# A change to a kernel

A Trainium2 kernel in raw Bass. Each change is traced through the code before it is run; then its result is given, and at the end why.

## The inputs

From the reference program:

~~~python
D_MODEL = 1024
BATCH = 1
SEQ = 512
DEPTH = 2
CHUNK = 64
N_MIXERS = 2
HEAD_SIZE = 64
N_HEADS = D_MODEL // HEAD_SIZE
D_FF = 4 * D_MODEL
CONV_WIDTH = 3
D_DECAY_LORA = 64
D_AAA_LORA = 64
D_MV_LORA = 32
D_GATE_LORA = 160
N_CONV_LAYERS = (DEPTH + 1) // 2
N_RWKV_LAYERS = DEPTH // 2
N_VRES = max(N_RWKV_LAYERS - 1, 0)
N_MOD = 6
NORM_EPS = 1e-6
GN_EPS = 64e-5
N_A_LAYERS = DEPTH // 2
N_B_LAYERS = DEPTH - N_A_LAYERS
GDN_HEADS = 8
GDN_DK = 128
GDN_DV = 128
GDN_KDIM = GDN_HEADS * GDN_DK
GDN_VDIM = GDN_HEADS * GDN_DV
QKV_DIM = 2 * GDN_KDIM + GDN_VDIM
GDN_PROJ_DIM = QKV_DIM + GDN_VDIM + 2 * GDN_HEADS
CONV_WIDTH_2 = 4
SB_HEADS = 8
SB_DH = D_MODEL // SB_HEADS
SB_DIM = SB_HEADS * SB_DH
Q_BLOCK = 128
D_FF_2 = -(-8 * D_MODEL // (3 * 256)) * 256
EPS = 1e-6
_drawn_inputs = setup_inputs
def setup_inputs(seed=0):
    out = dict(first_inputs(seed))
    for name, value in second_inputs(seed + 1).items():
        if name != "x":
            out[name + "_2"] = value
    return out
def setup_inputs(seed=0):
    import zlib
    import numpy as np
    out = dict(_drawn_inputs(seed))
    spreads = {}
    factors = {'rw_w1': 8.0,
     'rw_w2': 8.0,
     'rw_a0': 7.363,
     'rw_a1': 7.137,
     'rw_a2': 7.176,
     'rw_k_k': 2.97,
     'rw_ln_w': 7.011,
     'rw_ln_b': 8.0,
     'attn_norm_2': 5.245,
     'ffn_norm_2': 5.213,
     'gdn_o_gain_2': 8.0,
     'kv_norm_2': 24.507,
     'k_gain_2': 24.186,
     'sb_q_gain_2': 23.656}
    for name, (base, spread) in spreads.items():
        noise = np.random.default_rng([zlib.crc32(name.encode()), seed]).standard_normal(out[name].shape)
        drawn = base * np.exp(spread * noise) if base else spread * noise
        out[name] = __import__('jax').numpy.asarray(drawn.astype(out[name].dtype))
    for name, factor in factors.items():
        out[name] = (out[name] * factor).astype(out[name].dtype)
    return out
~~~

## The kernel

This version passes the check below. Parts that the changes do not touch are left out, as marked.

~~~python
from contextlib import ExitStack
import numpy as np
import concourse.bass as bass
from concourse import mybir
from concourse.alu_op_type import AluOpType as ALU
F32 = mybir.dt.float32
F32R = mybir.dt.float32r
ACT = mybir.ActivationFunctionType
SCRATCH = 4096
P = 128
T = 512
KT = 8
# ... lines 13 to 15 left out
    at = 0
# ... lines 17 to 51 left out
STREAM = {
    "cin": (12, 8, 256), "cout": (4, 8, 256), "m1": (32, 8, 256), "m2": (32, 16, 128),
    "lwa": (1, 8, 256), "lg": (1, 8, 160), "rkv": (12, 8, 256), "wo": (4, 8, 256),
    "gab": (1, 8, 128), "gin": (16, 8, 256), "gout": (4, 8, 256), "kv": (8, 8, 256), "sq": (4, 8, 256),
    "so": (4, 8, 256), "gu": (44, 8, 256), "dn": (32, 11, 128), "ada": (48, 4, 512),
}
def order():
# ... lines 59 to 77 left out
    add("wo", 0, 4)
# ... lines 79 to 81 left out
    add("gout", 0, 4)
    ffn(0)
    add("sq", 0, 4)
    add("kv", 0, 8)
    add("so", 0, 4)
# ... lines 87 to 91 left out
    def up(self, *step):
        self.n += 1
        if not self.final and step in self.value:
            raise ValueError(f"{self.handle.name} {step} counted twice")
        if self.final and self.value.get(step) != self.n:
            raise ValueError(f"{self.handle.name} {step} counted otherwise")
        self.value[step] = self.n
        return self.handle, 1
    def at(self, *step):
        return self.handle, (self.value[step] if self.final else 1)
class Ring:
# ... lines 103 to 105 left out
    def use(self, key, tally, *step, hold=False):
# ... lines 107 to 114 left out
        self.turn[key] = (i, self.last[i], tally)
        self.last[i] = (tally, step)
# ... lines 117 to 120 left out
    def free(self, key):
        _, last, tally = self.turn[key]
        return last[0].at(*last[1]) if last else (tally.handle, 0)
class Nothing:
    def then_inc(self, sem, n):
        return self
# ... lines 127 to 133 left out
    def wait_ge(self, sem, value):
        pass
# ... lines 136 to 138 left out
    def wait_ge(self, sem, value):
        if self.reached.get(sem.name, 0) < value:
            self.reached[sem.name] = value
            self.e.wait_ge(sem, value)
# ... lines 143 to 160 left out
def build(nc, x, cols, tab, w, lo2, out):
    ctx = ExitStack()
    with ctx:
        at = [SCRATCH + 128]
# ... lines 165 to 212 left out
            return ctx.enter_context(nc.semaphore(name))
        s_x, s_cols, s_tab = semaphore("s_x"), semaphore("s_cols"), semaphore("s_tab")
        s_st = [semaphore(f"s_st{i}") for i in range(3)]
        s_ad = [[semaphore(f"s_ad{d}{i}") for i in range(8)] for d in range(2)]
        s_lo, s_g2, s_gt, s_out = semaphore("s_lo"), semaphore("s_g2"), semaphore("s_gt"), semaphore("s_out")
        tallies = []
        def tally(name):
            tallies.append(Tally(semaphore(name)))
            return tallies[-1]
        mm, mod_mm, norm_mm = tally("dense_summed"), tally("mod_summed"), tally("norm_summed")
        scan_mm, gdn_mm, att_mm = tally("scan_summed"), tally("gdn_summed"), tally("att_summed")
        hi, half, out_act = tally("weight_high"), tally("input_high"), tally("out_activated")
# ... lines 225 to 230 stand in the diff
        sumsq, scan_pool, gdn_pool = tally("squares_added"), tally("scan_pool"), tally("gdn_pool")
        sched = order()
        chunk = [pos for pos, (name, _) in enumerate(sched) if name != "ada"]
        number = {sched[pos]: j for j, pos in enumerate(chunk)}
        def shape(j):
            return STREAM[sched[chunk[j]][0]]
        def runs(name, a, n):
            return [number[name, i] for i in range(a, a + n)]
        J = {"conv_in": runs("cin", 0, 12), "conv_out": runs("cout", 0, 4), "r": runs("rkv", 0, 4),
             "k": runs("rkv", 4, 4), "v": runs("rkv", 8, 4), "wo": runs("wo", 0, 4), "ab": runs("gab", 0, 1),
             "gout": runs("gout", 0, 4), "kk": runs("kv", 0, 4), "vv": runs("kv", 4, 4), "qq": runs("sq", 0, 4),
             "so": runs("so", 0, 4), "lora": runs("lwa", 0, 1) + runs("lg", 0, 1)}
# ... lines 243 to 260 left out
        take, flush, pending, done = {}, {}, [], [3]
# ... lines 262 to 266 left out
        def plan_upto(key, j):
            take[key] = []
            while j < len(chunk) and done[0] <= chunk[j]:
                name, i = sched[done[0]]
                take[key].append(done[0])
                done[0] += 1
                if name == "ada" and i % 2:
                    pending.append(i // 2)
        def plan_take(j):
            plan_columns(("take", j))
            stop = number["rkv", 11] if j <= number["rkv", 11] else len(chunk)
            if number["kv", 4] <= j <= number["kv", 7]:
                stop = number["so", 1]
# ... lines 280 to 285 stand in the diff
            name, i = sched[pos]
            _, kt, c = STREAM[name]
            if pos >= 3:
                before, b = sched[pos - 3]
# ... lines 290 to 296 stand in the diff
            _, kt, c = shape(j)
            n = kt * c
            e.wait_ge(*(scaled.at("rest") if sched[pos][0] == "lwa" else landed(pos)))
            if j >= 3:
                e.wait_ge(*mm.at(*spent[j - 3]))
            e.activation(WH[:, j % 3, 0:n], ST[:, pos % 3, 0:n], ACT.Copy).then_inc(*hi.up(j))
        def vector_low(e, j, part=0, parts=1):
            pos = chunk[j]
            _, kt, c = shape(j)
            n = kt * c
            cut = slice(n * part // parts, n * (part + 1) // parts)
            e.wait_ge(*hi.at(j))
# ... lines 309 to 315 stand in the diff
                    scalar_high(e, number[sched[pos]])
        def vector_take(e, key):
            vector_columns(e, key)
            for pos in take[key]:
                name, i = sched[pos]
                if name == "ada":
                    vector_sums(e, pos, i)
                else:
                    if name == "lwa":
                        vector_scale(e, pos)
                    vector_low(e, number[sched[pos]])
        def vector_scale(e, pos):
            tile = ST[:, pos % 3, :].rearrange("p (k c) -> p k c", k=KT)
# ... lines 329 to 483 left out
        def plan_split(tag):
            for k in range(KT):
                tmp.use(("split", tag, k), norm_vec, tag, "lo", k)
        def vector_split(e, tag, gcol, bcol, of=None, ks=range(KT)):
            def low(k):
                e.wait_ge(*half.at(tag, k))
                t = tmp.tile(("split", tag, k))
                if bcol:
                    e.scalar_tensor_tensor(out=HL[:, k, :], in0=t, scalar=bcol(k), in1=HH[:, k, :].bitcast(F32),
                                           op0=ALU.add, op1=ALU.subtract).then_inc(*norm_vec.up(tag, "lo", k))
                else:
                    e.tensor_tensor(HL[:, k, :], t, HH[:, k, :].bitcast(F32),
                                    ALU.subtract).then_inc(*norm_vec.up(tag, "lo", k))
# ... lines 497 to 519 left out
        def split_low(tag):
            return lambda k: norm_vec.at(tag, "lo", k)
        def tensor_group(e, tag, n, group, k, H, L, high, low):
# ... lines 523 to 534 left out
                e.matmul(ps[:, :], wl[:, k, cs], H[:, k, :], start=False, stop=False)
            if n == 0:
                e.wait_ge(*low(k))
            for m in group:
                ps, cs = big.tile((tag, m)), slice(P * (m - first), P * (m - first) + P)
                o = e.matmul(ps[:, :], wh[:, k, cs], L[:, k, :], start=False, stop=(k == kt - 1))
                if k == kt - 1:
                    o.then_inc(*mm.up(tag, m))
                elif tag in ("r", "k", "gout", "so", "qq") and m == 7:
                    o.then_inc(*took.up(tag, k))
        def tensor_dense(e, tag, H, L, high, low, after=None, hooked=True, begun=(0,), amid=None, first=0):
            for n, j in enumerate(J[tag]):
                if n < first:
# ... lines 548 to 554 stand in the diff
                        if amid and n == 0 and k == kt - 1:
                            amid()
                        tensor_group(e, tag, n, group, k, H, L, high, low)
                    if after and hooked:
                        for m in group:
                            after(m)
        def plan_residual(tag, squares):
            for n, j in enumerate(J[tag]):
                plan_take(j)
                per = shape(j)[2] // P
                for m in range(n * per, n * per + per):
                    big.use((tag, m), res, tag, m)
                    for t in squares_of(squares) if squares and m else ():
                        plan_square(t, m)
        def vector_residual(e, tag, gcol, layer, which, then=None):
            for m, ks in residual_turns(tag, then):
                if m % (8 // len(J[tag])) == 0:
                    vector_take(e, ("take", J[tag][m * len(J[tag]) // 8]))
# ... lines 573 to 584 left out
        def vector_low_input(e, tag, k):
            e.wait_ge(*half.at(tag, k))
            e.scalar_tensor_tensor(out=HL[:, k, :], in0=X[:, k, :], scalar=UNSCALED[tag](k),
                                   in1=HH[:, k, :].bitcast(F32), op0=ALU.mult,
                                   op1=ALU.subtract).then_inc(*norm_vec.up(tag, "lo", k))
        UNSCALED = {"ffn0": lambda k: col("ffn_norm", k), "ffn1": lambda k: col("ffn_norm", 8 + k),
                    "kv": lambda k: col("kv_norm", k), "attn1": lambda k: col("attn_norm", 8 + k)}
        def residual_turns(tag, then):
            for m in range(8):
                if not then:
                    yield m, ((), ())
                elif tag in ("gout", "so"):
# ... lines 597 to 599 left out
        def scalar_residual(e, tag, squares, then=None, before=None):
            for m, ks in residual_turns(tag, then):
# ... lines 602 to 609 left out
                for k in ks[1]:
                    scalar_high_input(e, then, k, mm.at(*before) if before else mm.at(tag, 7))
# ... lines 612 to 619 left out
        def plan_conv():
# ... lines 621 to 626 left out
            for n, j in enumerate(J["conv_in"]):
                plan_take(j)
                for m in (2 * n, 2 * n + 1):
                    if m % 6 in (0, 2):
                        big.use(("conv_in", m), out_act, "conv_in", m)
                        tmp.use(("gate", m), out_vec, "u", m + 1)
                    elif m % 6 in (1, 3):
                        big.use(("conv_in", m), out_vec, "u", m)
                    else:
                        big.use(("conv_in", m), out_vec, "y", m)
            plan_need("conv_out", 0, 2)
            plan_residual("conv_out", "mlp0")
        def conv_high(k):
            return out_act.at("conv_hi", k)
        def conv_low(k):
            return out_vec.at("conv_lo", k)
        def tensor_conv(e):
            e.wait_ge(s_tab, 16)
            e.wait_ge(*sml.free(("rms", "conv")))
            for k in range(KT):
                e.wait_ge(*square.at("conv", k))
                e.matmul(sml.tile(("rms", "conv"))[:, :], tb("ones"), tmp.tile(("square", "conv", k)) if k else ACC[:, :],
                         start=(k == 0), stop=(k == KT - 1)).then_inc(*norm_mm.up("conv", k))
# ... lines 650 to 656 stand in the diff
            for k in range(4, KT):
                for n in (0, 1):
                    tensor_group(e, "conv_in", n, [2 * n, 2 * n + 1], k, HH, HL, high, low)
            tensor_dense(e, "conv_in", HH, HL, high, low, first=2)
            tensor_columns(e, ("need", "conv_out"))
            tensor_dense(e, "conv_out", GH, GL, conv_high, conv_low)
        def scalar_conv(e):
            e.wait_ge(s_cols, 16)
            e.activation(SM[:, 0:8], CC[:, 0:8], ACT.Silu).then_inc(*norm_act.up("silu"))
            e.wait_ge(s_x, 16)
            for k in range(KT):
                scalar_square(e, "conv", k)
# ... lines 669 to 674 left out
            for n, j in enumerate(J["conv_in"]):
                scalar_take(e, ("take", j))
                for m in (2 * n, 2 * n + 1):
                    k = 2 * (m // 6) + m % 2
                    if m % 6 in (0, 2):
                        e.wait_ge(*mm.at("conv_in", m))
                        e.wait_ge(*tmp.free(("gate", m)))
                        e.activation(tmp.tile(("gate", m)), big.tile(("conv_in", m))[:, :],
                                     ACT.Copy).then_inc(*out_act.up("conv_in", m))
# ... lines 684 to 707 left out
        def vector_conv(e):
            e.wait_ge(*norm_act.at("silu"))
            for d, half_ in enumerate(("first half", "second half")):
# ... lines 711 to 714 left out
                vector_low(e, 2 * d)
# ... lines 716 to 724 left out
                if d == 0:
                    vector_low(e, 1)
            for n, j in enumerate(J["conv_in"]):
                vector_take(e, ("take", j))
                for m in (2 * n, 2 * n + 1):
                    ps = big.tile(("conv_in", m))
                    f = m % 2 if m % 6 > 3 else m % 6 // 2
                    k = 2 * (m // 6) + f
                    e.wait_ge(*mm.at("conv_in", m))
                    if m % 6 in (1, 3):
                        e.wait_ge(*out_act.at("conv_in", m - 1))
# ... lines 736 to 777 left out
        def scalar_up(e, tag, before):
            for n, j in enumerate(J[tag]):
                scalar_take(e, ("take", j))
                for m in (2 * n, 2 * n + 1):
# ... lines 782 to 788 left out
                    e.wait_ge(*mm.at(*before))
                    e.activation(GH[:, m, :], t, ACT.Identity).then_inc(*out_act.up(tag, "high", m))
        def vector_up(e, tag):
            for n, j in enumerate(J[tag]):
                vector_take(e, ("take", j))
# ... lines 794 to 810 left out
        def scalar_mlp(e, a, before, then):
# ... lines 812 to 814 left out
            scalar_split(e, f"mlp{a}", lambda k: modcol(a, 3, k), before)
            for g in range(2):
                scalar_up(e, f"up{a}{g}", (f"down{a}0", 7) if g else before)
# ... lines 818 to 840 left out
        def scalar_gate(e, tag, before, norm):
            for n, j in enumerate(J[tag]):
# ... lines 843 to 849 left out
                e.wait_ge(*mm.at(*before))
                e.activation(GH[:, n, :], t, ACT.Identity).then_inc(*out_act.up(tag, "high", n))
        def vector_gate(e, tag, norm):
            for n, j in enumerate(J[tag]):
                vector_take(e, ("take", j))
# ... lines 855 to 881 left out
        def scalar_swiglu(e, a, before, squares, then):
            for g in range(2):
                scalar_gate(e, f"gu{a}{g}", (f"dn{a}0", 7) if g else before, None if g else f"ffn{a}")
# ... lines 885 to 904 left out
        def plan_mix(tag):
            for k in range(KT):
                tmp.use(("split", "mix" + tag, k), norm_vec, "mix" + tag, "lo", k)
# ... lines 908 to 919 left out
                plan_mix(tag)
                for n, j in enumerate(J[tag]):
                    plan_take(j)
                    for m in (2 * n, 2 * n + 1):
                        big.use((tag, m), out_act, tag, m)
            return ahead(plan_pre)
        def ahead(pre):
            begun = {("pre", 0): pre(0)}
            for _ in range(AHEAD):
                next(begun["pre", 0])
            return begun
        def tensor_lora(e):
# ... lines 932 to 938 stand in the diff
                for part, w_ in enumerate((wh, wl)):
                    for c0, t0 in ((0, 1), (P, 0)):
                        e.matmul(ps[:, :], w_[:, k, c0:c0 + P], PH[:, k, t0:t0 + T],
                                 start=(k == 0 and part == 0 and c0 == 0), stop=False)
                e.wait_ge(*norm_vec.at("h", "lo", k))
                for c0, t0 in ((0, 1), (P, 0)):
                    o = e.matmul(ps[:, :], wh[:, k, c0:c0 + P], PL[:, k, t0:t0 + T], start=False,
                                 stop=(k == KT - 1 and c0 == P))
                o.then_inc(*(took.up("h", k) if k < KT - 1 else mm.up("lora", 0)))
# ... lines 948 to 954 stand in the diff
                e.wait_ge(*half.at("mixG", k))
                for i, c0 in ((2, 0), (3, 32)):
                    ps = big.tile(("lora", i))
                    e.matmul(ps[:, :], wh[:, k, c0:c0 + P], HH[:, k, :], start=(k == 0), stop=False)
                    e.matmul(ps[:, :], wl[:, k, c0:c0 + P], HH[:, k, :], start=False, stop=False)
                e.wait_ge(*norm_vec.at("mixG", "lo", k))
                for i, c0 in ((2, 0), (3, 32)):
                    o = e.matmul(big.tile(("lora", i))[:, :], wh[:, k, c0:c0 + P], HL[:, k, :], start=False,
                                 stop=(k == KT - 1))
                    if k == KT - 1:
                        o.then_inc(*mm.up("lora", i))
                if k < KT - 1:
# ... lines 967 to 970 left out
            tensor_columns(e, ("take", J["lora"][0]))
# ... lines 972 to 1013 left out
        def vector_mix(e, tag, n):
            def low(k):
# ... lines 1016 to 1018 left out
                e.tensor_tensor(HL[:, k, :], tmp.tile(("split", "mix" + tag, k)), HH[:, k, :].bitcast(F32),
                                ALU.subtract).then_inc(*norm_vec.up("mix" + tag, "lo", k))
# ... lines 1021 to 1029 left out
        def vector_projections(e):
# ... lines 1031 to 1034 left out
            def low(k):
                e.wait_ge(*half.at("h", k))
                e.tensor_tensor(PL[:, k, :], HT[:, k, :], PH[:, k, :].bitcast(F32),
                                ALU.subtract).then_inc(*norm_vec.up("h", "lo", k))
# ... lines 1039 to 1046 left out
            vector_take(e, ("take", J["lora"][0]))
            pre = vector_pre(e, 0)
            for tag, n in (("r", 0), ("k", 2), ("v", 3)):
                vector_mix(e, tag, n)
                if tag == "r":
                    vector_take(e, ("take", J["lora"][1]))
                for j in J[tag]:
                    vector_take(e, ("take", j))
# ... lines 1055 to 1068 left out
        wo0 = sched.index(("wo", 0))
        st0, j0 = wo0 % 3, number["wo", 0] % 3
# ... lines 1071 to 1110 left out
        def rwkv_order():
# ... lines 1112 to 1121 left out
            for n, at_ in ((0, 1), (0, 2), (0, 3), (0, 4), (1, 15), (2, 16), (2, 17)):
                out.insert(len(out) - POST + at_, ("wo", n))
# ... lines 1124 to 1190 left out
        def plan_wo(n):
            if n < 2:
                plan_upto(("early", n), J["wo"][n])
# ... lines 1194 to 1202 left out
        def plan_rwkv(begun):
            in_turn(RWKV, {"pre": plan_pre, "inv": plan_inv, "post": plan_post, "wo": plan_wo}, begun)
            plan_need("wo", 1, 2)
            plan_residual("wo", "mlp1")
# ... lines 1207 to 1256 left out
                o = e.matmul(prep_b.tile(("at", m))[rows(hh), 64 * c:64 * c + 64], RI[b][rows(hh), c, 128:192],
                             tb("idk", rows(hh)), start=True, stop=True)
# ... lines 1259 to 1290 left out
        def scalar_pre(e, m):
# ... lines 1292 to 1309 left out
            else:
                e.wait_ge(*norm_vec.at("mixv", "lo", 7))
# ... lines 1312 to 1323 left out
            e.activation(RH[b][:, :, 64:128], h64(prep_b.tile(("at", m))[:, :]),
                         ACT.Copy).then_inc(*scan_act.up("at", m))
# ... lines 1326 to 1340 left out
        def vector_pre(e, m):
# ... lines 1342 to 1347 left out
            e.tensor_scalar(T6, KK[:, m, :], col("k_k", m), None, ALU.mult).then_inc(*scan_vec.up("kk", m))
# ... lines 1349 to 1403 left out
            e.tensor_tensor(TT[b][:, :, :], BG[b][:, :, 128:192], over(tb2("up"), 8),
                            ALU.mult).then_inc(*scan_vec.up("t00", m))
# ... lines 1406 to 1414 left out
        def pool_pre(e, m):
# ... lines 1416 to 1422 left out
            e.wait_ge(*scan_vec.at("kk", m))
# ... lines 1424 to 1630 left out
            e.wait_ge(*scan_mm.at("yt", m))
            e.wait_ge(*scan_vec.at("bonus", m))
            e.wait_ge(*scan_pool.at("k", m))
            e.scalar_tensor_tensor(out=y, in0=prep_b.tile(("yt", m))[:, :], scalar=col("ln_w", m), in1=RR[:, m, :],
                                   op0=ALU.mult, op1=ALU.add).then_inc(*scan_vec.up("z", m))
            e.wait_ge(*scan_vec.at("z", m))
            e.wait_ge(*scan_act.at("go", m))
            e.scalar_tensor_tensor(out=y, in0=y, scalar=col("ln_b", m), in1=VV[:, m, :], op0=ALU.add,
                                   op1=ALU.mult).then_inc(*scan_vec.up("gated", m))
            yield
            e.wait_ge(*scan_act.at("high", m))
            e.tensor_tensor(HL[:, m, :], y, HH[:, m, :].bitcast(F32), ALU.subtract).then_inc(*scan_vec.up("low", m))
            yield
# ... lines 1644 to 1650 stand in the diff
            for k in range(3, 7):
                tensor_group(e, "wo", 0, [0, 1], k, HH, HL, scan_high, scan_low)
            yield
        def scalar_wo(e, n):
            if n == 0:
                e.wait_ge(*scan_mm.at("y0", 6))
            else:
                e.wait_ge(*scan_mm.at("y0", 7))
            if n < 2:
                scalar_take(e, ("early", n))
            for _ in range(4):
                yield
        def vector_wo(e, n):
            if n == 0:
                for part in range(4):
                    vector_low(e, J["wo"][0], part, 4)
# ... lines 1667 to 1671 left out
        def tensor_rwkv(e):
            begun = tensor_projections(e)
            e.wait_ge(*out_act.at("v", 7))
            in_turn(RWKV, {"pre": lambda m: tensor_pre(e, m), "inv": lambda m: tensor_inv(e, m),
                           "post": lambda m: tensor_post(e, m), "wo": lambda n: tensor_wo(e, n)}, begun)
            tensor_columns(e, ("need", "wo"))
            tensor_dense(e, "wo", HH, HL, scan_high, scan_low, begun=(7,))
        def scalar_rwkv(e):
            begun = scalar_projections(e)
            e.wait_ge(*mm.at("v", 7))
            in_turn(RWKV, {"pre": lambda m: scalar_pre(e, m), "inv": lambda m: scalar_inv(e, m),
                           "post": lambda m: scalar_post(e, m), "wo": lambda n: scalar_wo(e, n)}, begun)
            scalar_residual(e, "wo", "mlp1")
        def vector_rwkv(e):
# ... lines 1686 to 1688 left out
            in_turn(RWKV, {"pre": lambda m: vector_pre(e, m), "inv": lambda m: vector_inv(e, m),
                           "post": lambda m: vector_post(e, m), "wo": lambda n: vector_wo(e, n)}, begun)
            vector_low(e, J["wo"][1])
            vector_columns(e, ("need", "wo"))
            vector_residual(e, "wo", lambda m: modcol(1, 2, m), 1, 2)
        def pool_rwkv(e):
# ... lines 1695 to 1707 left out
            in_turn(RWKV, {"pre": lambda m: pool_pre(e, m), "inv": lambda m: iter(()), "post": lambda m: iter(()),
                           "wo": lambda m: iter(())}, begun)
# ... lines 1710 to 1722 left out
        SETS = []
# ... lines 1724 to 1749 left out
        def gdn_order():
            ahead_ = [("project", h) for h in range(8) for _ in range(GDN_PROJECT)]
            out, ahead_ = ahead_[:24], ahead_[24:]
            for h in range(9):
                for i in range(GDN_FRONT):
# ... lines 1755 to 1764 left out
                    if h == 8:
                        if i % 2 == 0 and i < 14:
                            out.append(("split", i // 2))
                        if i > 2 and i % 4 != 1:
                            out.append(("gout", 0))
# ... lines 1770 to 1775 left out
        def vector_settle(e, key):
            for j, part in settled[key]:
                vector_low(e, j, part, 2)
        def plan_weights(h, n):
# ... lines 1780 to 1783 left out
            due.extend((number[sched[pos]], part) for pos in take["take", j] for part in range(2))
# ... lines 1785 to 1840 left out
        def plan_gout(_):
# ... lines 1842 to 1844 left out
            for m in (2, 3):
                gdn_b.use(("gout", m), res, "gout", m, hold=True)
            while True:
                yield
        def plan_gdn():
# ... lines 1850 to 1854 left out
            big.use(("ab", 0), gdn_vec, "u")
            tmp.use(("dt",), gdn_vec, "decay cum")
            plan_rms("final")
            sml.use(("gc",), gdn_vec, "columns")
            sml.use(("betas",), gdn_vec, "betas")
            in_turn(GDN, {"project": plan_project, "head": plan_head, "low": plan_low, "split": no_steps,
                          "take": plan_weights_late, "gout": plan_gout})
            plan_settle("gdn", len(due))
            plan_residual("gout", "ffn0")
        def tensor_project(e, h):
            for n, j in enumerate(J[f"gin{h}"]):
                if h == 0:
                    tensor_columns(e, ("take", j))
# ... lines 1868 to 1874 stand in the diff
                        for part, (a, b) in enumerate(((wh, HH), (wl, HH), (wh, HL))):
                            o = e.matmul(ps[:, :], a[:, k, c0:c0 + P], b[:, k, :], start=(k == 0 and part == 0),
                                         stop=(k == KT - 1 and part == 2))
                        if k == KT - 1:
                            o.then_inc(*mm.up(f"gin{h}", r))
                        yield
        def scalar_project(e, h):
            for n, j in enumerate(J[f"gin{h}"]):
                if h == 0:
                    scalar_take(e, ("take", j))
                for r in (2 * n, 2 * n + 1):
                    for k in range(KT - 1):
                        yield
# ... lines 1888 to 1906 left out
            tensor_columns(e, ("take", J[f"gin{key[0]}"][key[1]]))
# ... lines 1908 to 1920 left out
        def tensor_sums(e, h, r):
            sq = SETS[h % 2][("e", "w")[r]]
            e.wait_ge(*gdn_b.free(("sums", h)))
            e.wait_ge(*gdn_act.at("square", h, r))
            for c2 in range(4):
                o = e.matmul(gdn_b.tile(("sums", h))[:, 4 * r + c2:4 * r + c2 + 1], sq[:, P * c2:P * c2 + P],
# ... lines 1927 to 2179 left out
            e.tensor_tensor(TTh[:, :, :], AL[:, :, 64:128], bc(tg2("up")), ALU.mult).then_inc(*gdn_vec.up("t00", h))
# ... lines 2181 to 2256 left out
                            ALU.mult).then_inc(*gdn_pool.up("masked", h))
            yield
            e.wait_ge(*gdn_vec.at("t00", h))
            e.tensor_tensor(TTh[:, :, :], TTh[:, :, :], bc(tb("idk")), ALU.add).then_inc(*gdn_pool.up("t0", h))
            yield
        def out_high(k):
            return half.at("o", k)
        def out_low(k):
            return norm_vec.at("o", "lo", k)
        def tensor_gout(e):
            e.wait_ge(*gdn_act.at("raw", 7, 3))
            e.wait_ge(*gdn_b.free(("gout", 2)))
# ... lines 2269 to 2275 stand in the diff
            project = tensor_project(e, 0)
            tensor_rms(e, "attn0", EX)
            tensor_dense(e, "ab", HH, HL, split_high("attn0"), split_low("attn0"))
            tensor_rms(e, "final")
            in_turn(GDN[:24], {"project": lambda h: project})
            ps = sml.tile(("gc",))
            e.wait_ge(*gdn_vec.at("decay cum"))
            e.wait_ge(*gdn_act.at("beta"))
            e.wait_ge(*sml.free(("gc",)))
            e.wait_ge(*sml.free(("betas",)))
            for c in range(4):
                e.transpose(sml.tile(("betas",))[:, 8 * c:8 * c + 8], GG[32:40, P * c:P * c + P],
# ... lines 2288 to 2295 left out
            in_turn(GDN[24:], {"project": lambda h: tensor_project(e, h), "head": lambda h: tensor_head(e, h),
                               "low": no_steps, "split": no_steps, "gout": lambda _: tensor_gout(e),
                               "take": lambda key: tensor_weights(e, key)},
                    {("project", 0): project})
            tensor_dense(e, "gout", HH, HL, out_high, out_low, begun=(7, 7))
# ... lines 2301 to 2305 left out
        def scalar_gdn(e):
# ... lines 2307 to 2328 left out
            in_turn(GDN[24:], {"project": lambda h: scalar_project(e, h), "head": lambda h: scalar_head(e, h),
                               "low": no_steps, "split": lambda k: scalar_out(e, k), "gout": no_steps,
                               "take": lambda key: scalar_weights(e, key)},
                    {("project", 0): project})
            scalar_residual(e, "gout", "ffn0", "ffn0")
        def vector_out(e, k):
            e.wait_ge(*half.at("o", k))
            e.tensor_tensor(HL[:, k, :], OF[:, k, :], HH[:, k, :].bitcast(F32),
                            ALU.subtract).then_inc(*norm_vec.up("o", "lo", k))
            yield
        def vector_gdn(e):
            vector_rms(e, "attn0", 1e-12)
            vector_split(e, "attn0", lambda k: SM[:, 48 + k:49 + k], None)
            vector_take(e, ("take", J["ab"][0]))
# ... lines 2343 to 2374 left out
            in_turn(GDN[24:], {"project": lambda h: vector_project(e, h), "head": lambda h: vector_head(e, h),
                               "low": lambda key: vector_late(e, key), "split": lambda k: vector_out(e, k),
                               "take": lambda key: vector_weights(e, key), "gout": no_steps},
                    {("project", 0): project})
            vector_settle(e, "gdn")
            vector_residual(e, "gout", None, 0, 0, "ffn0")
        def pool_gdn(e):
# ... lines 2382 to 2386 left out
            in_turn(GDN, {"project": no_steps, "head": lambda h: pool_head(e, h), "low": no_steps,
                          "split": no_steps, "gout": no_steps, "take": no_steps})
# ... lines 2389 to 2396 left out
        NORMED = {"kk": (KS, "k_gain"), "qq": (QS, "q_gain")}
# ... lines 2398 to 2407 left out
        def normed_ahead(tag, m):
            return [(tag, m - 1)] if m else [("qq", 7)] if tag == "kk" else []
# ... lines 2410 to 2422 left out
        def plan_sb():
            plan_rms("sb")
            plan_normed("qq")
            plan_normed("kk")
            for n, j in enumerate(J["vv"]):
                plan_take(j)
                for i in range(4 * n, 4 * n + 4):
# ... lines 2430 to 2432 left out
                    if i == 1:
                        plan_norm("kk", 7)
            plan_upto("attend", number["so", 1])
            plan_attend()
            plan_residual("so", "ffn1")
# ... lines 2438 to 2466 left out
        def scalar_normed(e, tag):
            for n, j in enumerate(J[tag]):
                scalar_take(e, ("take", j))
                for m in (2 * n, 2 * n + 1):
                    if m == 7 and tag == "qq":
                        for k in range(KT // 2, KT):
                            scalar_high_input(e, "kv", k, read("qq", ("qq", 7), k))
                    if m == 0 and tag == "kk":
                        scalar_norm(e, "qq", 7)
# ... lines 2476 to 2478 left out
                    elif tag == "kk":
                        e.wait_ge(*att_vec.at("qq", "normed", 4 + m))
                    e.activation(SQ[:, m % 4, :], big.tile((tag, m))[:, :],
                                 ACT.Square).then_inc(*att_act.up(tag, "square", m))
                    if m == 1 and tag == "qq":
                        scalar_rms(e, "sb")
                    if m == 6 and tag == "qq":
                        for k in range(KT // 2):
                            scalar_high_input(e, "kv", k, read("qq", ("qq", 7), k))
                    if m:
                        scalar_norm(e, tag, m - 1)
        def vector_normed(e, tag):
            for n, j in enumerate(J[tag]):
                for m in (2 * n, 2 * n + 1):
                    if m == 1 and tag == "qq":
                        vector_rms(e, "sb")
                        e.wait_ge(*norm_vec.at("sb", "eps"))
                    if m == 7 and tag == "qq":
                        for k in range(2, KT):
                            vector_low_input(e, "kv", k)
                    for t, i in normed_ahead(tag, m):
                        vector_norm_sum(e, t, i)
                        if m == 6 and tag == "qq":
# ... lines 2502 to 2509 stand in the diff
                for h, j in unit(t + 1):
                    if j == 3:
                        e.wait_ge(*att_vec.at("kk", "normed", h))
                    e.wait_ge(*score_b.free(("z", h, j)))
                    e.matmul(score_b.tile(("z", h, j))[:, 0:T - P * j], KS[:, h, P * j:P * j + P], QS[:, h, P * j:T],
                             start=True, stop=True).then_inc(*att_mm.up("z", h, j))
                for h, j in unit(t - 4):
                    e.wait_ge(*att_vec.at("weight", h, j))
                    if j == 3:
                        e.wait_ge(*out_b.free(("o", h)))
                    e.matmul(out_b.tile(("o", h))[:, P * j:T], VT[:, j, P * h:P * h + P], ATT[h % 4][:, 0:T - P * j],
                             start=(j == 3), stop=(j == 0), skip_group_check=True).then_inc(*att_mm.up("o", h, j))
# ... lines 2522 to 2531 left out
        def scalar_attend(e):
            for t in range(len(ATTEND) + 5):
                if t == 1:
                    e.wait_ge(*att_vec.at("kk", "normed", 7))
# ... lines 2536 to 2588 left out
                        e.wait_ge(*att_act.at("high", h))
                        e.tensor_tensor(HL[:, h, :], out_b.tile(("o", h))[:, :], HH[:, h, :].bitcast(F32),
                                        ALU.subtract).then_inc(*att_vec.up("low", h))
        def attended_high(k):
            return att_act.at("high", k)
        def attended_low(k):
            return att_vec.at("low", k)
        def tensor_sb(e):
            def normed(tag):
                return lambda m: tensor_norm(e, tag, m - 1) if m else None
            tensor_dense(e, "qq", HH, HL, split_high("attn1"), split_low("attn1"), normed("qq"),
                         amid=lambda: tensor_rms(e, "sb"))
            tensor_dense(e, "kk", HH, HL, split_high("kv"), split_low("kv"), normed("kk"),
# ... lines 2602 to 2608 stand in the diff
                    if i == 0:
                        e.wait_ge(*norm_vec.at("sb", "rstd"))
                        e.wait_ge(*sml.free(("rcol",)))
                        for q in range(4):
                            o = e.matmul(sml.tile(("rcol",))[:, q:q + 1], RST[:, P * q:P * q + P], tb("ident")[:, 0:1],
                                         start=True, stop=True)
                        o.then_inc(*att_mm.up("rcol"))
                    if i == 1:
                        tensor_norm(e, "kk", 7)
                    for k in range(KT):
                        for part, (a, b) in enumerate(((wh, HH), (wh, HL), (wl, HH))):
                            o = e.matmul(ps[:, 0:256], b[:, k, ts], a[:, k, :], start=(k == 0 and part == 0),
                                         stop=(k == KT - 1 and part == 2))
                    o.then_inc(*mm.up("vv", i))
            tensor_attend(e)
            tensor_dense(e, "so", HH, HL, attended_high, attended_low)
        def scalar_sb(e):
            scalar_normed(e, "qq")
            scalar_normed(e, "kk")
            for n, j in enumerate(J["vv"]):
                scalar_take(e, ("take", j))
                for i in range(4 * n, 4 * n + 4):
                    if i == 1:
                        scalar_norm(e, "kk", 7)
                    e.wait_ge(*mm.at("vv", i))
                    e.wait_ge(*att_vec.at("rcol"))
                    e.activation(VT[:, i % 4, 256 * n:256 * n + 256], big.tile(("vv", i))[:, 0:256], ACT.Identity,
# ... lines 2636 to 2642 stand in the diff
            vector_normed(e, "qq")
            vector_normed(e, "kk")
            for n, j in enumerate(J["vv"]):
                if n:
                    vector_take(e, ("take", j))
                else:
                    e.wait_ge(*att_mm.at("rcol"))
                    e.tensor_copy(RCOL, sml.tile(("rcol",))[:, 0:4]).then_inc(*att_vec.up("rcol"))
                    vector_norm_sum(e, "kk", 7)
                    vector_norm(e, "kk", 7)
                    vector_take(e, ("take", j))
            vector_take(e, "attend")
# ... lines 2655 to 2660 stand in the diff
        plan_rwkv(plan_projections())
        plan_mlp(1, "final")
        plan_gdn()
        plan_swiglu(0, "sb")
        plan_sb()
        plan_swiglu(1, None)
        def tensor_program(e):
            tensor_conv(e)
            tensor_mlp(e, 0)
            tensor_rwkv(e)
            tensor_mlp(e, 1)
            tensor_gdn(e)
            tensor_swiglu(e, 0)
            tensor_sb(e)
            tensor_swiglu(e, 1)
        def scalar_program(e):
# ... lines 2677 to 2681 left out
            scalar_mlp(e, 1, ("wo", 7), "final")
            scalar_gdn(e)
            scalar_swiglu(e, 0, ("gout", 7), "sb", "attn1")
            scalar_sb(e)
            scalar_swiglu(e, 1, ("so", 7), None, None)
# ... lines 2687 to 2703 left out
        def sync_program(e):
# ... lines 2705 to 2707 left out
            for pos in range(len(sched)):
# ... lines 2709 to 2711 left out
                if sched[pos] == ("wo", 0):
# ... lines 2713 to 2715 left out
                if sched[pos] == ("wo", 1):
# ... lines 2717 to 2721 left out
                if sched[pos] == ("so", 2):
# ... lines 2723 to 2750 left out
def layout(inputs):
# ... lines 2752 to 2794 left out
    w = {
# ... lines 2796 to 2799 left out
        "rkv": cat(*[chunks(a) for a in rkv]), "wo": chunks(g["rw_w_o"][0]),
        "gab": chunks(gab, 128), "gin": chunks(np.concatenate(heads, axis=1)), "gout": chunks(g["gdn_w_out_2"][0]),
        "kv": chunks(g["w_kv_2"]), "sq": chunks(g["sb_w_q_2"][0]), "so": chunks(g["sb_w_out_2"][0]),
# ... lines 2803 to 2821 left out
~~~

## The check

Each version is built for the chip and then run in the instruction-level simulator with its race detector on. The run must end, and the outputs must be finite and agree with the reference within bounds. A version can fail by a data race, a semaphore race, a deadlock, NaN or inf, wrong values, a read of memory that it has not written, or a refusal by the build. The simulator fills memory that was never written with NaN and refuses most reads of bytes that still belong to an earlier tile. The race detector takes semaphore waits and drains, with what follows from them, as order. Queue order serves between TensorE's matmuls and transposes, except in the row-tile case below; on another engine it does not order a compute instruction's write after an earlier compute instruction's read, whatever the distance. It also counts as data races, when nothing orders them, two engines on one PSUM bank and 32-partition quadrant, reads included; two matmuls from different row tiles of one tiling mode into one bank and quadrant; and two Pool instructions in which different Q7 cores both read or both write the same 16 partitions, the cores being counted from each operand's start partition. A wait on an engine's compute instruction covers its earlier compute instructions. Most reads of SBUF or PSUM bytes last written under another tensor's name are refused, padding included.

## Change 1, to the kernel above

~~~diff
--- before.py
+++ after.py
@@ -225,6 +225,7 @@
         norm_act, square = tally("norm_activated"), tally("squared")
         scan_act, gdn_act, att_act = tally("scan_activated"), tally("gdn_activated"), tally("att_activated")
         lo, ada, mod = tally("weight_low"), tally("ada_weighted"), tally("mod_ready")
+        pool_lo = tally("weight_low_by_gpsimd")
         norm_vec, out_vec, res = tally("norm_vector"), tally("out_vector"), tally("residual_added")
         scan_vec, gdn_vec, att_vec = tally("scan_vector"), tally("gdn_vector"), tally("att_vector")
         took, scaled = tally("input_read"), tally("weight_scaled")
@@ -280,6 +281,9 @@
             plan_upto(("take", j), min(j + 2, stop))
         big, sml, tmp = Ring(PS[0:4]), Ring(PS[4:8]), Ring([TMP[:, 0, :], TMP[:, 1, :]])
         turn = [sum(1 for p in range(pos) if p % 3 == pos % 3) for pos in range(len(sched))]
+        POOLED = range(number["sq", 2], number["kv", 6])
+        def low_done(j):
+            return pool_lo.at(j) if j in POOLED else lo.at(j)
         def landed(pos):
             return s_st[pos % 3], 16 * (turn[pos] + 1)
         def sync_load(e, pos):
@@ -290,7 +294,7 @@
                 if before == "ada":
                     e.wait_ge(*ada.at(b, 3))
                 else:
-                    e.wait_ge(*lo.at(number[before, b]))
+                    e.wait_ge(*low_done(number[before, b]))
             e.dma_start(ST[:, pos % 3, 0:kt * c], w[name][i]).then_inc(s_st[pos % 3], 16)
         def scalar_high(e, j):
             pos = chunk[j]
@@ -309,7 +313,7 @@
             o = e.tensor_tensor(WL[:, j % 3, cut], ST[:, pos % 3, cut], WH[:, j % 3, cut].bitcast(F32),
                                 ALU.subtract)
             if part == parts - 1:
-                o.then_inc(*lo.up(j))
+                o.then_inc(*(pool_lo if j in POOLED else lo).up(j))
         def scalar_take(e, key):
             for pos in take[key]:
                 if sched[pos][0] != "ada":
@@ -548,7 +552,7 @@
                     continue
                 tensor_columns(e, ("take", j))
                 _, kt, c = shape(j)
-                e.wait_ge(*lo.at(j))
+                e.wait_ge(*low_done(j))
                 tiles = [n * (c // P) + i for i in range(c // P)]
                 for group in ([tiles] if n == 0 else [[m] for m in tiles]):
                     for k in range(begun[n] if n < len(begun) else 0, kt):
@@ -650,7 +654,7 @@
             high, low = split_high("conv"), split_low("conv")
             tensor_columns(e, "first half")
             for n in (0, 1):
-                e.wait_ge(*lo.at(J["conv_in"][n]))
+                e.wait_ge(*low_done(J["conv_in"][n]))
                 for k in range(4):
                     tensor_group(e, "conv_in", n, [2 * n, 2 * n + 1], k, HH, HL, high, low)
             tensor_columns(e, "second half")
@@ -932,7 +936,7 @@
             j = J["lora"][0]
             wh, wl = halves(j)
             ps = big.tile(("lora", 0))
-            e.wait_ge(*lo.at(j))
+            e.wait_ge(*low_done(j))
             e.wait_ge(*big.free(("lora", 0)))
             for k in range(KT):
                 e.wait_ge(*half.at("h", k))
@@ -948,7 +952,7 @@
             tensor_columns(e, ("take", J["lora"][1]))
             j = J["lora"][1]
             wh, wl = halves(j)
-            e.wait_ge(*lo.at(j))
+            e.wait_ge(*low_done(j))
             for i in (2, 3):
                 e.wait_ge(*big.free(("lora", i)))
             for k in range(KT):
@@ -1644,7 +1648,7 @@
         def tensor_wo(e, n):
             if n < 2:
                 return
-            e.wait_ge(*lo.at(J["wo"][0]))
+            e.wait_ge(*low_done(J["wo"][0]))
             for k in range(3):
                 tensor_group(e, "wo", 0, [0, 1], k, HH, HL, scan_high, scan_low)
             yield
@@ -1868,7 +1872,7 @@
                 wh, wl = halves(j)
                 for r in (2 * n, 2 * n + 1):
                     ps, c0 = pro_b.tile(("raw", h, r)), P * (r % 2)
-                    e.wait_ge(*lo.at(j))
+                    e.wait_ge(*low_done(j))
                     e.wait_ge(*pro_b.free(("raw", h, r)))
                     for k in range(KT):
                         e.wait_ge(*norm_vec.at("attn0", "lo", k))
@@ -2269,7 +2273,7 @@
             e.wait_ge(*gdn_b.free(("gout", 3)))
             for k in range(7):
                 for n in (0, 1):
-                    e.wait_ge(*lo.at(J["gout"][n]))
+                    e.wait_ge(*low_done(J["gout"][n]))
                     tensor_group(e, "gout", n, [2 * n, 2 * n + 1], k, HH, HL, out_high, out_low)
                     yield
         def tensor_gdn(e):
@@ -2502,8 +2506,6 @@
                             for k in range(2):
                                 vector_low_input(e, "kv", k)
                         vector_norm(e, t, i)
-                    if m == (7 if tag == "qq" and n == 3 else 2 * n):
-                        vector_take(e, ("take", j))
         def tensor_attend(e):
             e.wait_ge(*out_act.at("vv", 15))
             for t in range(-1, len(ATTEND) + 4):
@@ -2602,7 +2604,7 @@
                          amid=lambda: tensor_norm(e, "qq", 7))
             for n, j in enumerate(J["vv"]):
                 wh, wl = halves(j)
-                e.wait_ge(*lo.at(j))
+                e.wait_ge(*low_done(j))
                 for i in range(4 * n, 4 * n + 4):
                     ps, ts = big.tile(("vv", i)), slice(P * (i % 4), P * (i % 4) + P)
                     e.wait_ge(*big.free(("vv", i)))
@@ -2636,7 +2638,7 @@
                                  scale=RCOL[:, i % 4:i % 4 + 1]).then_inc(*out_act.up("vv", i))
             scalar_take(e, "attend")
             e.table("natural_log_exp_and_others")
-            e.wait_ge(*lo.at(number["so", 1]))
+            e.wait_ge(*low_done(number["so", 1]))
             scalar_attend(e)
             scalar_residual(e, "so", "ffn1", "ffn1")
         def vector_sb(e):
@@ -2655,6 +2657,8 @@
             vector_attend(e)
             vector_residual(e, "so", None, 0, 0, "ffn1")
         def pool_sb(e):
+            for j in POOLED:
+                vector_low(e, j)
             pool_squares(e, "ffn1")
         plan_conv()
         plan_mlp(0, "rwkv")
~~~

### Trace

**Step 1. Hunks in order.**
- New tally `pool_lo`: one more semaphore.
- New `POOLED = range(number["sq", 2], number["kv", 6])` and `low_done(j)`, which picks `pool_lo.at(j)` or `lo.at(j)`.
- `sync_load`: the reuse wait on slot `ST[:, pos % 3]` goes through `low_done`.
- `vector_low`: the increment goes to `pool_lo` for pooled chunks.
- `tensor_dense`, `tensor_conv`, both lora waits, `tensor_wo`, `tensor_project`, `tensor_gout`, the `vv` loop and the `so` 1 wait in `scalar_sb`: `lo.at` becomes `low_done`.
- `vector_normed`: the `vector_take(e, ("take", j))` calls for `qq` and `kk` are removed.
- `pool_sb`: `for j in POOLED: vector_low(e, j)` comes before `pool_squares(e, "ffn1")`.

**Step 2. Does POOLED equal the set of removed lows?** `plan_upto` is inclusive (`done[0] <= chunk[j]`) and `plan_take` passes `min(j + 2, stop)`. The chunk before sq0 is the last `dn` chunk, whose take ends at sq1. Then:
- take(sq0) gives sq2, take(sq1) gives sq3, take(sq2) gives kv0 and take(sq3) gives kv1.
- take(kv0) gives kv2, and so on to take(kv3), which gives kv5.

`J["vv"]` starts at kv4, and take(kv4) gives kv6, take(kv5) kv7, take(kv6) so0, take(kv7) so1 (stop `number["so", 1]`). The removed lows are therefore sq2, sq3 and kv0 to kv5, eight chunks. The range from sq2 up to but excluding kv6 has 2 + 6 = 8. Nothing is missing and nothing is done twice.

**Step 3. Did the removed takes carry anything else?** `vector_take` also calls `vector_columns` and handles `ada` positions. The printed tail of `order()` shows `gout`, `ffn(0)`, `sq`, `kv`, `so`. The 48 `ada` chunks of 512 columns, two halves each, make 24 * 512 = 12288 = 2 layers * 6 * 1024 columns. The last use printed is layer 1 (`modcol(1, 2, m)`, then the mlp1 split), before the GDN part. Their exact positions are left out, but those consumers need them before `sq`. Hence no sums or columns should remain for these keys. `lwa` scaling does not occur in this range either.

**Step 4. Tally bookkeeping.** `up` is called once per pooled j, only from Pool, in rising order: `pool_lo` reaches sq2=1, sq3=2, kv0=3, ..., kv5=8. `lo` loses those eight steps and is still raised only by Vector; the two-pass table renumbers it. An `at` on a missing step would raise a KeyError in the final pass. The printed waits all use `low_done`, and pooled j go to `pool_lo`. Can a wait be met by different increments? Each semaphore has a single incrementing engine, so it cannot.

**Step 5. Is the Pool's read ordered after its inputs?** `e.wait_ge(*hi.at(j))` precedes the `tensor_tensor`. `scalar_high` waits `landed(pos)` and then writes `WH[:, j % 3]` with `hi.up(j)`. Thus ST is loaded and WH written before the Pool reads either. All three operands are in SBUF; GPSIMD may not touch PSUM, and none is touched.

**Step 6. Is the slot in WL free?** First trip, sq2: its slot was last used by chunk sq2-3, a `dn` chunk. `scalar_high(sq2)` waits `mm.at(*spent[j - 3])`, the last product reading that slot, and TensorE had waited for that chunk's Vector low. The chain from Vector write to matmul to Scalar to hi to Pool write holds. Middle trip, kv1: the previous user is sq2, whose low was by Pool; `tensor_dense` waits `low_done(sq2)`, and its last matmul gates hi(kv1). Last trip, kv5: gated by kv2 in the same way. Handing back, Vector's kv6 writes the slot of kv3: hi(kv6) waits the end of kv3, and TensorE had waited `pool_lo` for kv3. That handover from Pool to Vector is closed by the same line.

**Step 7. ST reuse.** The load at pos waits `low_done(number[before, b])` for pos-3. For example, the load of kv3 waits `pool_lo` of kv0, the Pool's completed read; Scalar's read precedes it through hi. For kv6 it waits kv3's, again on `pool_lo`. so0 waits kv5's. No DMA can overtake the Pool.

**Step 8. Readers that leaned on Vector's old lo increments.** A wait on Vector covered its earlier instructions, so which consumers lose cover?
- In `qq` and `kk`, HL is guarded per k by `norm_vec` through `low(k)`.
- `vv` reads the same HL after `kk` has waited for every k.
- PSUM banks use `big.free` and `sml.free`; in attend, `att_vec.at("kk", "normed", h)` guards KS, and as the same tally rises in Vector's order it covers the earlier `qq` norms too.
- Scalar's SQ reuse has `att_vec.at("qq", "normed", 4 + m)` in the printed `kk` branch; the branch before it is left out.

Vector itself lost waits on hi(j). Its norms and `vector_low_input` have their own waits (`half.at("kv", k)`, where `scalar_high_input` waits `read("qq", ...)`). The inner lines of `vector_norm` are left out.

**Step 9. The wait before attention.** `low_done(number["so", 1])` still resolves to `lo`. If it protects memory shared with weights, do Pool's reads fall before it? hi(so1) follows the end of kv6, and TensorE waited `low_done(kv5)` earlier on its queue. So all eight Pool lows lie behind it.

**Step 10. Cycles.** Pool runs sq2 to kv5 after its earlier parts, then the `ffn1` squares, which depend on the `so` residual, later than all of kv. Each Pool low needs hi(j), Scalar's order is unchanged, and hi(j) needs chunk j-3 only. hi(sq2) needs a `dn` chunk; TensorE at sq2 needs pool low(sq2). Dependencies go strictly back by three. The Pool's preceding work (lines left out) belongs to the earlier parts and has no reason to wait on sq2's products. No cycle appears.

**Step 11. Pool legality and cores.** A GPSIMD elementwise TENSOR_TENSOR is an ordinary instruction, as the Trainium skill's "GPSIMD Engine Reference" states; the kernel already issues it in the Pool parts (`gdn_pool` "t0"). Every new operand starts at partition 0 with 128 partitions, so each Q7 core keeps its own 16, and neighbouring lows do not cross cores. n = 8 * 256 = 2048 elements fits WL. It computes in fp32, so the residue is the same. The shared port costs time only, and the change takes one more semaphore.

**Step 12. Weighing.** No fault was found. The riskiest new access is Pool's write of `WL[:, j % 3]` against TensorE's reads of chunk j-3; `e.wait_ge(*mm.at(*spent[j - 3]))` in `scalar_high` followed by `e.wait_ge(*hi.at(j))` closes it. The remaining doubt is in left-out lines that might rely on Vector's old waits. The forecast is a pass.

Verdict before the run: it passes the check (chance of passing: 87 in 100).

### Result

The version passed the check.

## Why change 1 passed

A near version deadlocked:

~~~text
DeadlockException: Deadlock detected!
simulate(): machine quiescent with 29 timeline(s) still parked — deadlock:
  core 0 I-22682: parked on SemWait { wait: SyncWait { sync_type: semaphore, id: 140, ant_name: Some("weight_low"), wait_mode: sem_ge_imm, wait_value: Some(204), wait_reg: None }, receive_overhead_ns: 12 }
  core 0 I-2727: parked on SemWait { wait: SyncWait { sync_type: semaphore, id: 126, ant_name: Some("dense_summed"), wait_mode: sem_ge_imm, wait_value: Some(269), wait_reg: None }, receive_overhead_ns: 8 }
[cut]
~~~

From that version to this one (the hunks that bear on the fault; 9 others are left out):

~~~diff
--- before.py
+++ after.py
@@ -226,4 +226,5 @@
         scan_act, gdn_act, att_act = tally("scan_activated"), tally("gdn_activated"), tally("att_activated")
         lo, ada, mod = tally("weight_low"), tally("ada_weighted"), tally("mod_ready")
+        pool_lo = tally("weight_low_by_gpsimd")
         norm_vec, out_vec, res = tally("norm_vector"), tally("out_vector"), tally("residual_added")
         scan_vec, gdn_vec, att_vec = tally("scan_vector"), tally("gdn_vector"), tally("att_vector")
@@ -281,4 +282,7 @@
         big, sml, tmp = Ring(PS[0:4]), Ring(PS[4:8]), Ring([TMP[:, 0, :], TMP[:, 1, :]])
         turn = [sum(1 for p in range(pos) if p % 3 == pos % 3) for pos in range(len(sched))]
+        POOLED = range(number["sq", 2], number["kv", 6])
+        def low_done(j):
+            return pool_lo.at(j) if j in POOLED else lo.at(j)
         def landed(pos):
             return s_st[pos % 3], 16 * (turn[pos] + 1)
@@ -291,5 +295,5 @@
                     e.wait_ge(*ada.at(b, 3))
                 else:
-                    e.wait_ge(*lo.at(number[before, b]))
+                    e.wait_ge(*low_done(number[before, b]))
             e.dma_start(ST[:, pos % 3, 0:kt * c], w[name][i]).then_inc(s_st[pos % 3], 16)
         def scalar_high(e, j):
@@ -310,5 +314,5 @@
                                 ALU.subtract)
             if part == parts - 1:
-                o.then_inc(*lo.up(j))
+                o.then_inc(*(pool_lo if j in POOLED else lo).up(j))
         def scalar_take(e, key):
             for pos in take[key]:
@@ -549,5 +553,5 @@
                 tensor_columns(e, ("take", j))
                 _, kt, c = shape(j)
-                e.wait_ge(*lo.at(j))
+                e.wait_ge(*low_done(j))
                 tiles = [n * (c // P) + i for i in range(c // P)]
                 for group in ([tiles] if n == 0 else [[m] for m in tiles]):
@@ -2650,5 +2653,4 @@
                     vector_norm_sum(e, "kk", 7)
                     vector_norm(e, "kk", 7)
-                    e.wait_ge(*lo.at(POOLED[-1]))
                     vector_take(e, ("take", j))
             vector_take(e, "attend")
@@ -2656,8 +2658,6 @@
             vector_residual(e, "so", None, 0, 0, "ffn1")
         def pool_sb(e):
-            e.wait_ge(*lo.at(POOLED[0] - 1))
             for j in POOLED:
                 vector_low(e, j)
-                e.wait_ge(*lo.at(j))
             pool_squares(e, "ffn1")
         plan_conv()
~~~

The easiest place to break is the count a waiter compares with. `Tally.up` gives each step the next `self.n` as the programs are traced, one engine after another, not as the chip executes.

STREAM has 211 chunks outside `ada`; eight of them (sq2 to kv5) move to the Pool. The near version kept all of them on `lo`. With Vector's 203 lows numbered before the Pool's, sq2 becomes 204, exactly the `weight_low` value in the message. When sq2's low completes, the semaphore stands far below that, because Vector's later lows need products of later chunks. So whoever waits for sq2 stays parked. The Pool's `e.wait_ge(*lo.at(j))` after its own low would park too. Which engine I-22682 belongs to is not printed. The chained waits in `pool_sb` and `vector_sb` order the increments but cannot change their numbers.

Here `o.then_inc(*(pool_lo if j in POOLED else lo).up(j))` gives each semaphore one incrementing engine, so traced count and execution order agree, and `low_done` sends each waiter to the right one. sq2 is 1 and kv5 is 8 on `pool_lo`. The rule comes from the code; the message confirms it. WL and ST reuse stays closed by the `mm.at(*spent[j - 3])`, `hi.at(j)` and `low_done` waits.

The trace in hindsight. The forecast was right. Step 4 decided it: one engine increments `pool_lo`, with sq2=1 and kv5=8. It did not say that a shared tally would number the Pool's lows after Vector's 203, which is what the near version's 204 shows. Steps 2, 6 and 7 recount correctly: eight chunks, slots handed over at distance three. Step 3 rested on left-out positions of the `ada` chunks, step 8 on the unprinted inside of `vector_norm` and the left-out branch before the `kk` one, and step 10 on unprinted Pool work. The pass settles those doubts for the simulator only.

To carry over. When work moves to another engine in a kernel whose semaphore values are counted while the programs are traced, check that each tally is still raised by one engine, or that traced numbering equals execution order; recount the first moved step's wait value.
